# A change to a kernel

A Trainium2 kernel in raw Bass. Each change is traced through the code before it is run; then its result is given, and at the end why.

## The inputs

From the reference program:

~~~python
D_MODEL = 1024
BATCH = 1
SEQ = 256
DEPTH = 1
CHUNK = 64
EPS = 1e-6
D_CONV = D_MODEL
CONV_K = 31
SSM_EXPAND = 2
D_INNER = SSM_EXPAND * D_MODEL
SSM_HEADDIM = 64
SSM_HEADS = D_INNER // SSM_HEADDIM
SSM_GROUPS = 4
SSM_HPG = SSM_HEADS // SSM_GROUPS
SSM_STATE = 128
SSM_CONV_K = 4
N_BRANCHES = 2
IN_GLU = 2 * D_CONV
IN_Z = D_INNER
IN_XBC = D_INNER + 2 * SSM_GROUPS * SSM_STATE
IN_DT = SSM_HEADS
IN_GATE = N_BRANCHES * D_MODEL
D_IN_PROJ = IN_GLU + IN_Z + IN_XBC + IN_DT + IN_GATE
MOE_GROUPS = 8
MOE_EXPERTS_PER_GROUP = 8
N_EXPERTS = MOE_GROUPS * MOE_EXPERTS_PER_GROUP
MOE_TOP_K = 2
D_FF_EXPERT = D_MODEL // 2
MOE_BLOCK = 128
DEPTH_2 = 2
MLA_HEADS = 8
MLA_NOPE = 64
MLA_ROPE = 32
MLA_QK = MLA_NOPE + MLA_ROPE
MLA_V = 64
MLA_Q_RANK = 384
MLA_KV_RANK = 256
ROPE_BASE = 10000.0
Q_BLOCK = 128
GLA_HEADS = 4
GLA_DK = 64
GLA_DV = 128
GLA_GATE_RANK = 16
GLA_TAU = 16.0
GLA_CHUNK = 64
S5_CH = 512
S5_GROUP = 16
S5_GROUPS = S5_CH // S5_GROUP
S5_STATE = 64
def setup_inputs(seed=0):
    out = dict(first_inputs(seed))
    for name, value in second_inputs(seed + 1).items():
        if name != "x":
            out[name + "_2"] = value
    return out
def setup_inputs(seed=0):
    import zlib
    import numpy as np
    out = dict(_drawn_inputs(seed))
    spreads = {}
    factors = {'norm1_g': 7.474,
     'cv_dw_b': 8.0,
     'cv_ln_g': 8.0,
     'cv_ln_b': 8.0,
     'ssm_conv_b': 8.0,
     'd_skip': 99.575,
     'ssm_norm_g': 8.0,
     'b_grp': 8.0,
     'b_er': 7.026,
     'norm1_g_2': 2.864,
     'mla_q_norm_g_2': 8.0,
     'mla_kv_norm_g_2': 8.0,
     'mla_q_head_g_2': 8.0,
     'mla_k_head_g_2': 8.0,
     'gla_b_gate_2': 2.951,
     'gla_out_g_2': 5.898,
     's5_lam_re_2': 64.0,
     's5_lam_im_2': 16.573,
     's5_b_re_2': 31.744,
     's5_b_im_2': 31.768,
     's5_c_re_2': 32.36,
     's5_c_im_2': 32.544,
     's5_log_dt_2': 21.202,
     's5_b_glu_2': 58.622,
     'gate_b_2': 8.0,
     'norm2_g_2': 4.143}
    for name, (base, spread) in spreads.items():
        noise = np.random.default_rng([zlib.crc32(name.encode()), seed]).standard_normal(out[name].shape)
        drawn = base * np.exp(spread * noise) if base else spread * noise
        out[name] = jnp.asarray(drawn.astype(out[name].dtype))
    for name, factor in factors.items():
        out[name] = (out[name] * factor).astype(out[name].dtype)
    return out
~~~

## The kernel

This version passes the check below. Parts that the changes do not touch are left out, as marked.

~~~python
from contextlib import ExitStack
import numpy as np
import concourse.bass as bass
from concourse import mybir
F32 = mybir.dt.float32
I32 = mybir.dt.int32
U32 = mybir.dt.uint32
F32R = mybir.dt.float32r
ALU = mybir.AluOpType
ACT = mybir.ActivationFunctionType
AX = mybir.AxisListType
D = 1024
T = 256
# ... lines 14 to 17 left out
NMORE = NBLK - NEAR
# ... lines 19 to 27 left out
PAR = [("c", 8), ("bada", 48), ("n1g", 8), ("cw", 248), ("cb", 8), ("lng", 8), ("lnb", 8), ("sw", 96), ("sb", 24),
       ("dtb", 1), ("alog", 1), ("dsk", 16), ("sng", 16), ("n2g", 8), ("fg", 8)]
# ... lines 30 to 33 left out
CONST = [("ident", 128), ("ones", 128), ("amask", 128), ("lmask", 128), ("before", 128), ("iota", 256), ("upto", 64),
         ("kthr", 8), ("shift", 1), ("m64", 64), ("first", 2), ("id32", 32), ("cos", 32), ("sin", 32), ("index", 1)]
ROWS = [("brt", 72), ("qhg0", 96), ("khg0", 96), ("qhg1", 96), ("khg1", 96)]
def offsets(table):
    at, out = 0, {}
    for name, width in table:
        out[name] = (at, width)
# ... lines 41 to 46 stand in the diff
    "mm_pt": ("mm_x", 24), "mm_spread": ("mm_rt", 2), "ginv": ("tail", 24), "mm_q": ("x_turned", 8),
    "cut_high": ("fallen", 32), "cut_low": ("pos", 2), "oc_high": ("logits", 1), "oc_low": ("dst", 2),
    "mid_mean": ("neg", 2), "mid_inverse": ("dv", 2), "out_half": ("group_sum", 2), "demodulated": ("asg", 2), "ff_high": ("high", 16), "ff_low": ("low", 16), "mm_ff": ("mm_tail", 24),
# ... lines 50 to 52 left out
    "gqk": ("mod", 12), "h_mid": ("mu", 1), "h_out": ("n1_scaled", 8), "uc_sum": ("pads", 2), "head_sum": ("pads", 3), "expert_end0": ("par", 16), "expert_end1": ("x", 16), "expert_end2": ("const", 16), "hid_low": ("rest", 1), "hid_sq": ("taps", 8), "hid_sum": ("cs_parts", 1),
# ... lines 54 to 56 left out
class Line:
    def __init__(self, e, sem):
        self.e, self.sem, self.count, self.last = e, sem, {}, None
# ... lines 60 to 66 left out
    def done(self, ins, sem=None):
        sem = self.sem if sem is None else sem
        n = self.count[sem.name] = self.count.get(sem.name, 0) + 1
        ins.then_inc(sem, 1)
        self.last = (sem, n)
        return self.last
class Ring:
    def __init__(self, e, banks, named, emptied):
        self.e, self.banks, self.open, self.named, self.emptied = e, list(banks), set(), named, emptied
    def take(self, name):
        b = next(b for b in self.banks if b not in self.open)
# ... lines 78 to 87 left out
class Kernel:
    def __init__(self, nc, ctx, a, out):
# ... lines 90 to 93 left out
        self.pb = single + [self.pair[:, i, :] for i in range(2)] + [ctx.enter_context(nc.psum_tensor(f"pb{i}", [128, 512], F32)) for i in range(4, 8)]
# ... lines 95 to 98 left out
        self.par_t, self.const_t, self.rows_t = self.sb("par", [128, pn]), self.sb("const", [128, cn]), self.sb("rows", [128, rn])
        self.par = lambda name: self.par_t[:, po[name][0]:po[name][0] + po[name][1]]
# ... lines 101 to 107 left out
            self.ring = first.enter_context(nc.sbuf_tensor("ring", [128, NSLOT, 4096], F32))
            self.ar = first.enter_context(nc.sbuf_tensor("ar", [128, 93, 256], F32))
        self.raw = self.sb("raw", [128, 2, 4096], F32R)
        self.parts = self.sb("parts", [128, 4, 4096], F32R)
# ... lines 112 to 116 left out
        self.held, self.bank = {}, {}
    def sb(self, name, shape, dt=F32):
        return self.ctx.enter_context(self.nc.sbuf_tensor(name, shape, dt))
    def s(self, name):
        name = AFTER[name][0] if name in AFTER else name
        if name not in self.sems:
            self.sems[name] = self.ctx.enter_context(self.nc.semaphore(f"s_{name}"))
        return self.sems[name]
    def at(self, name, n):
        return self.s(name), AFTER[name][1] + n if name in AFTER else n
# ... lines 127 to 132 left out
    def slot(self, i, shape):
# ... lines 134 to 159 left out
        ins = e.matmul(k.pb[SUMS][:, tt:tt + 1], k.tiles(85 + g % 2, 1)[:, 0, 128 * tt:128 * tt + 128], k.con("ones")[:, 0:1],
                       start=(first and tt == 0), stop=(last and tt == 1))
# ... lines 162 to 168 left out
    at = ADDED[name]
# ... lines 170 to 175 left out
    at, sums = ADDED[name], k.tiles(89, 1)[:, 0, :]
# ... lines 177 to 185 left out
def group_square(k, o, m, x):
    if m % 4 == 0 and m >= 8:
        o.e.wait_ge(*k.at("group_summed", m // 4 - 1))
    elif m % 4 and m >= 3:
        before = m - 2 if (m - 2) % 4 else m - 3
        o.e.wait_ge(*k.at("group_added", 3 * (before // 4) + before % 4))
# ... lines 192 to 234 left out
        for _ in range(fills_at(p)):
# ... lines 236 to 252 left out
def mixer_slot(k, e, what, i, shape):
    n = LOADS.index((what, i))
    e.wait_ge(*k.at(f"slot{n % 4}", 16 * (n // 4 + 1)))
    return k.slot(n % 4, shape)
def mixer_sp(k, e):
    a, w_in = k.a, k.a["w_in"]
    e.dma_start(k.par_t[:, :], a["par"]).then_inc(k.s("par"), 16)
    e.dma_start(k.h[:, :, :], a["xT"].rearrange("(k p) n -> p k n", p=128)).then_inc(k.s("x"), 16)
    e.dma_start(k.const_t[:, :], a["const"]).then_inc(k.s("const"), 16)
    for n, (what, i) in enumerate(LOADS):
        if n >= 4:
            e.wait_ge(*mixer_used(k, *LOADS[n - 4]))
        c0 = {"ada": 512 * i, "a": 512 * i, "b": 1024 + 512 * i, "x": 4096 + 512 * i, "dt": 0, "f": 2048 + 512 * i if i < 4 else 5152 + 512 * i}[what]
        wide = 128 if what == "dt" else 512
        w = {"ada": a["w_ada"], "dt": a["w_dt"]}.get(what, w_in)
        e.dma_start(k.slot(n % 4, [128, 8, wide]), w_tile(w, 0, 8, c0, c0 + wide)).then_inc(k.s(f"slot{n % 4}"), 16)
    for n, (what, i) in enumerate(TAIL_LOADS):
        if n < 2:
            e.wait_ge(*mixer_used(k, *last_in_slot(n)))
        else:
            e.wait_ge(*k.at("low", 2 * n - 2))
# ... lines 274 to 276 left out
        e.dma_start(k.slot(n % 2, [128, 16, 256] if what == "ssm" else [128, 8, 512]), src).then_inc(k.s(f"raw{n % 2}"), 16)
    e.wait_ge(*k.at("mm_tail", 8))
    e.dma_start(k.flat(33, 576).rearrange("p (k n) -> p k n", n=72), a["w_rt"].rearrange("(k p) n -> p k n", p=128)).then_inc(k.s("w_rt"), 16)
# ... lines 280 to 306 left out
        e.matmul(p, wh, both, start=first, stop=False)
        return e.matmul(k.pb[b][:, 0:T], wl, xh, start=False, stop=False)
    e.matmul(k.pb[b][:, 0:T], wl, xh, start=False, stop=False)
    return e.matmul(p, wh, both, start=False, stop=True)
def split_parts(k, j):
    i = LOADS.index(SPLIT[j]) % 4
    low, high = (k.raw[:, i, :] if i < 2 else k.parts[:, i - 2, :]), k.parts[:, 2 + j % 2, :]
    return k.slot(i, [128, 8, 512]), low.rearrange("p (k n) -> p k n", k=8), high.rearrange("p (k n) -> p k n", k=8)
def split_high(k, o, j, half):
    raw, low, high = split_parts(k, j)
    n = LOADS.index(SPLIT[j])
    o.e.wait_ge(*k.at(f"slot{n % 4}", 16 * (n // 4 + 1)))
# ... lines 319 to 323 left out
def split_low(k, o, j, half):
    raw, low, high = split_parts(k, j)
# ... lines 326 to 331 left out
def ada_rows(k, e, ring, blk):
    w = mixer_slot(k, e, "ada", blk, [128, 8, 512])
    b = ring.take(("ada", blk))
    for i in range(4):
        for g in range(4):
            kt, c0 = 4 * (g // 2) + i, 256 * (g % 2)
# ... lines 338 to 344 left out
        ins = e.matmul(k.pb[b][:, i:4:2], k.scratch(17, 256)[:, 128 * i:128 * i + 128], k.con("first"), start=True, stop=True)
    ins.then_inc(k.s("ada_columns"), 1)
    ring.until(b, *k.at("mod", blk + 1))
def mixer_pe(k, e, emptied):
    m_ = Mix(k)
    n1, uc, xa, z = m_.n1, m_.uc, m_.xa, m_.z
    ring = Ring(e, [0, 1, 2, 3, 4, 5, 6], k.bank, emptied)
# ... lines 352 to 359 left out
    def product(name, w, c0, cols=128):
        b = ring.take(name)
        return b, k.group(e, k.pb[b][0:cols, 0:T], [(w[:, i, c0:c0 + cols], rhs[i]) for i in range(8)])
    def projection(what, blk, i):
# ... lines 364 to 373 left out
        _, wl, wh = split_parts(k, j)
# ... lines 375 to 399 left out
    b, ins = product(("dt", 0), mixer_slot(k, e, "dt", 0, [128, 8, 128]), 0)
# ... lines 401 to 412 left out
        b, ins = product(("f", n), w, 128 * (n % 4))
        ins.then_inc(k.s("mm_f"), 1)
        ring.until(b, *k.at("zg", n + 1))
    for _ in range(FIRST_FILLS):
# ... lines 417 to 420 left out
        ins = k.turn(e, k.pb[b][:, 32 * i:32 * i + 32], x, 32)
# ... lines 422 to 487 left out
        (wl, wh), (xl, xh) = w, x
# ... lines 489 to 500 left out
    for j in range(8):
        e.wait_ge(*k.at("low", 2 * j + 2))
# ... lines 503 to 508 left out
        for i in range(cols):
# ... lines 510 to 517 left out
            if n == 18:
                logits = ring.take(("logits", 0))
                e.wait_ge(*k.at("w_rt", 16))
# ... lines 521 to 532 left out
def mixer_ac(k, e, o):
    m_ = Mix(k)
    n1, uc, xa, z, g = m_.n1, m_.uc, m_.xa, m_.z, m_.g
    e.wait_ge(*k.at("par", 16))
# ... lines 537 to 586 left out
    o.done(o.after().activation(m_.ex, m_.ex, ACT.Exp, scale=-1.0))
    o.done(o.after().activation(m_.ea, k.par("alog"), ACT.Exp))
    o.done(o.after().activation(m_.ex, m_.ex, ACT.Ln, bias=1.0), k.s("ln1p"))
# ... lines 590 to 604 left out
    def decay(h):
        lbuf, bc = m_.lb[h % 6], k.pb[k.bank["cs", h // 2]][:, 256 * (h % 2):256 * (h % 2) + 256]
        c0, c1, cr = (m_.col[:, x + h:x + h + 1] for x in (64, 96, 128))
# ... lines 608 to 617 left out
    for _ in range(FIRST_FILLS):
# ... lines 619 to 626 left out
        for _ in range(fills_at(p - 1) if p else 0):
# ... lines 628 to 637 left out
    for _ in range(fills_at(PAIRS)):
# ... lines 639 to 675 left out
def tail_high(k, o, j):
    shape = tail_shape(j)
    slot, landed = tail_raw(j)
    raw, (low, high) = k.slot(slot, [128] + shape), halves(k, j, shape)
    o.e.wait_ge(*k.at(f"raw{slot}", landed))
# ... lines 681 to 691 left out
def tail_low(k, o, j):
    shape = tail_shape(j)
    raw, (low, high) = k.slot(tail_raw(j)[0], [128] + shape), halves(k, j, shape)
    s = shape[0] // 2
    for i in range(2):
        o.e.wait_ge(*k.at("high", 2 * j + i + 1))
        o.done(o.e.tensor_tensor(low[:, s * i:s * i + s, :], raw[:, s * i:s * i + s, :], high[:, s * i:s * i + s, :].bitcast(F32), ALU.subtract), k.s("low"))
def mixer_ve(k, e, o):
# ... lines 700 to 707 left out
    def ada_add(blk):
        e.wait_ge(*k.at("ada_columns", blk + 1))
        c0 = 4 * blk
        o.done(o.after().tensor_tensor(k.mod[:, c0:c0 + 4], k.pb[k.bank["mod", blk]][:, 0:4], k.par("bada")[:, c0:c0 + 4], ALU.add), k.s("mod"))
    e.wait_ge(*k.at("par", 16))
# ... lines 713 to 728 left out
        for _ in range(min(n, ready[0] - taps[0])):
# ... lines 730 to 873 left out
    for j in range(8):
# ... lines 875 to 877 left out
        if j == 7:
            e.wait_ge(*k.at("w_rt", 16))
# ... lines 880 to 911 left out
        self.at, self.f = 0, k.flat(8, 1280)
# ... lines 913 to 940 left out
ORDER = [(q, r, j) for q in range(NBLK // 4) for r in range(3) for j in range(4) if (q, j) != (DOUBLE, 1)]
# ... lines 942 to 947 left out
def matrix_home(k, n, kt):
    where, at = HOMES[n % MATRICES]
    home = k.ring[:, at, :] if where == "ring" else k.flat(at, 4096)
# ... lines 951 to 961 left out
def all_quads(k, e, quad, behind=None):
    for q in range(QUADS):
        if q == QUADS - 1:
            e.wait_ge(*k.at("table", 2))
            count = e.value_load(k.tab[0:1, NMORE:NMORE + 1], min_val=0, max_val=NMORE)
# ... lines 967 to 976 left out
def moe_sp(k, e):
    a = k.a
    held = {}
    def used(n):
        q, r, _ = ORDER[n]
# ... lines 982 to 991 left out
    def quad(q):
# ... lines 993 to 1000 left out
        for r, name in enumerate(("w1", "w3", "w2")):
            kt = 8 if r < 2 else 4
            rows = [slice(0, kt // 2), slice(kt // 2, kt)] if in_halves(q, r) else [slice(0, kt)]
            for half, part in enumerate(rows):
                for j in range(4):
# ... lines 1006 to 1016 left out
                    home = matrix_home(k, n, kt)[:, part, :]
                    landed = k.s(matrix_landed(n, half)[0])
                    if q < NEAR // 4:
                        e.dma_start(home, src).then_inc(landed, 16)
                    else:
                        e.dma_start(home, src, cond=filled[j]).then_inc(landed, 16)
    all_quads(k, e, quad)
def moe_pe(k, e, emptied):
    v = Moe(k)
    emptied[SUMS] = k.at("root", ROOT["h"] + 1)
    ring = Ring(e, [0, 1, 2, SUMS], k.bank, emptied)
# ... lines 1028 to 1031 left out
        ins = k.turn(e, k.pb[lg][:, 72 * tt:72 * tt + 72], v.rl[0:72, 128 * tt:128 * tt + 128], 72)
    ins.then_inc(k.s("logits_turned"), 1)
    ring.until(lg, *k.at("lg", 3))
    for tt in range(2):
        for half in range(2):
# ... lines 1037 to 1039 left out
            ins.then_inc(k.s("n2_turned"), 1)
# ... lines 1041 to 1050 left out
    k.group(e, k.pb[more][0:64, 0:1], [(v.asg[:, i, :], ones[:, 0:1]) for i in range(2)]).then_inc(k.s("counted"), 1)
    def count_more(step):
        p = k.pb[more]
        e.wait_ge(*k.at("blocks", step))
        if step == 1:
            e.matmul(p[0:64, 2:5], k.con("upto")[0:64, :], v.nb, start=True, stop=True)
            e.matmul(p[0:64, 5:8], ones[0:64, 0:64], v.nb, start=True, stop=True).then_inc(k.s("counted"), 1)
        elif step == 2:
            e.matmul(p[0:64, 8:9], k.con("upto")[0:64, :], v.pick[:, 0:1], start=True, stop=True)
            e.matmul(p[0:64, 9:10], ones[0:64, 0:64], v.pick[:, 1:2], start=True, stop=True).then_inc(k.s("counted"), 1)
        else:
            e.matmul(p[0:1, 10:10 + NMORE], k.con("index")[0:64, :], v.cmp, start=True, stop=True)
            e.matmul(p[:, PLACES:PLACES + 64], ones[0:64, :], v.dg, start=True, stop=True).then_inc(k.s("counted"), 1)
# ... lines 1064 to 1152 left out
def moe_ac(k, e, o):
# ... lines 1154 to 1160 left out
    for n in range(4):
        e.wait_ge(*k.at("n2_turned", n + 1))
# ... lines 1163 to 1194 left out
def moe_ve(k, e, o):
# ... lines 1196 to 1200 left out
    o.done(e.tensor_tensor(k.misc[:, 20:28], k.par("fg"), k.par("n1g0"), ALU.mult))
    o.done(e.tensor_tensor(squared_gain(k), k.par("fg"), k.par("fg"), ALU.mult))
    e.wait_ge(*k.at("root", ROOT["h"] + 1))
    o.done(e.reciprocal(v.inv, v.root), k.s("inverse"))
    both = range(2)
# ... lines 1206 to 1253 left out
    def count_more(step):
        p = k.pb[k.bank["count", 0]]
        e.wait_ge(*k.at("counted", step + 1))
# ... lines 1257 to 1261 left out
            o.done(e.tensor_scalar(v.nb[:, 2:3], v.nb[:, 0:1], 1.5, None, ALU.is_gt), k.s("blocks"))
# ... lines 1263 to 1268 left out
            o.done(o.after().tensor_tensor(v.pick[:, 1:2], v.pick[:, 0:1], v.nb[:, 0:1], ALU.mult), k.s("blocks"))
# ... lines 1270 to 1295 left out
    def quad(q):
# ... lines 1297 to 1301 left out
        row = o.done(o.after().tensor_scalar(v.row, place, 128.0 * q, None, ALU.subtract))
# ... lines 1303 to 1353 left out
    o.done(e.tensor_copy(final_norm(k), inv))
def final_norm(k):
    return k.tiles(92, 1)[:, 0, :]
# ... lines 1357 to 1361 left out
UNITS = [("cq0", (0, 512), 0, 128, "ve"), ("cq1", None, 128, 128, "ve"), ("cq2", None, 256, 128, "ac"), ("ckv0", None, 384, 128, "ac"),
         ("ckv1", (512, 928), 0, 128, "ac"), ("kpe0", None, 128, 32, "ve"), ("kpe1", None, 128, 32, "ve"), ("gq0", None, 160, 128, "ac"),
         ("gq1", None, 288, 128, "ac"),
         ("su0", (2096, 2608), 128, 128, "ac"), ("su1", None, 256, 128, "ac"), ("su2", None, 384, 128, "ac"), ("gr3", None, 0, 128, "ac"),
         ("su3", (2608, 2736), 0, 128, "ac"),
         ("gk0", (928, 1184), 0, 128, "ac"), ("gk1", None, 128, 128, "ac"),
         ("gv0", (1184, 1696), 0, 512, "ve"), ("gv1", None, 0, 512, "ve"),
         ("lr", (1696, 2096), 0, 16, "ve"), ("gr0", None, 16, 128, "ac"), ("gr1", None, 144, 128, "ac"), ("gr2", None, 272, 128, "ac")]
# ... lines 1370 to 1375 stand in the diff
    n = sum(u[4] == on for u in UNITS)
    return f"unit_{on}", l * n + sum(u[4] == on for u in UNITS[:i + 1])
# ... lines 1378 to 1380 left out
class Units:
    def __init__(self, parts, behind=0):
        self.parts, self.behind, self.asked, self.n = parts, behind, 0, 0
    def more(self, count):
        self.asked += count
        while self.n < self.asked - self.behind:
            self.n += next(self.parts)
    def settle(self):
        while self.n < self.asked:
            self.n += next(self.parts)
    def upto(self, name):
        self.asked = max(self.asked, AT[name] + 1)
        while self.n <= AT[name]:
            self.n += next(self.parts)
PHASES = [("squares", 0), ("sums", 0), ("roots", 0), ("latent", 0)]
for _t in range(2):
    PHASES += [(_p, _t) for _p in ("project", "heads", "head_roots", "rope_q", "turn_q", "rope_k", "turn_k", "keep_k")]
# ... lines 1398 to 1419 left out
    at = sum(FIRST_BRANCH[:step])
    return range(at, at + FIRST_BRANCH[step]) if step >= 0 else range(0)
class Layer:
    def __init__(self, k, l):
# ... lines 1424 to 1445 left out
        self.at = k.scratch(17, 512).rearrange("p (b n) -> p b n", b=2)
# ... lines 1447 to 1455 left out
        names = ("lr", "st", "a", "b", "kr", "r", "th", "dn", "e", "s1", "sh", "re", "im", "m2", "cr", "ci", "u", "w")
        self.p = {n: f[:, 16 * i:16 * i + 16] for i, n in enumerate(names)}
# ... lines 1458 to 1463 stand in the diff
        self.both = [both_halves(k, 56 + m if m < 24 else m - 24, 24 + m) for m in range(32)]
        self.relu, self.hsq = k.tiles(80, 2), k.tiles(82, 2)
def unit_place(v, name):
    for x in ("cq", "ckv", "gq", "gk", "gr", "su"):
        if name.startswith(x) and name[len(x):].isdigit():
            to = {"cq": v.cq, "ckv": v.ckv, "gq": v.gq, "gk": v.gk, "gr": v.gr, "su": v.su}[x]
            return to[:, int(name[len(x):]), :], ACT.Silu if x == "gr" else ACT.Copy
    return {"kpe0": v.kpe[:, 0, :], "kpe1": v.kpe[:, 1, :], "gv0": v.gv[:, 0, :], "gv1": v.gv[:, 1, :], "lr": v.lr[0:16, :]}[name], None
CUTS = [("w_br_s5_2", 0, 1, [4, 1024])]
def as_parts(k, i, shape):
    x = k.raw[:, i, :] if i < 2 else k.parts[:, i - 2, :]
    return x.rearrange("p (k n) -> p k n", k=shape[0])
def cut_high(k, o, l, b):
    name, raw, high, shape = CUTS[b]
    i, count = k.held[l, name]
    o.e.wait_ge(*k.at(f"layer_slot{i}", count))
    o.e.wait_ge(*k.at("mm_branch", 24 * l + 8))
    s = shape[0] // 2
    for half in range(2):
        o.done(o.e.activation(as_parts(k, high, shape)[:, s * half:s * half + s, :], k.slot(raw, [128] + shape)[:, s * half:s * half + s, :], ACT.Copy), k.s("cut_high"))
def cut_low(k, o, l, b):
    name, raw, high, shape = CUTS[b]
    s = shape[0] // 2
    for half in range(2):
# ... lines 1488 to 1493 stand in the diff
def ff_source(a, l, j):
    if j < 2:
# ... lines 1496 to 1500 left out
class Slots:
    def __init__(self, k, l):
        self.k, self.l, self.count = k, l, [0] * 4
        self.free = [None] * 4
    def load(self, e, name, i, shape, src, used):
        if self.free[i] is not None:
            e.wait_ge(*self.k.at(*self.free[i]))
        self.count[i] += 16
        e.dma_start(self.k.slot(i, shape), src).then_inc(self.k.s(f"layer_slot{i}"), 16)
        self.k.held[self.l, name] = (i, self.count[i])
        self.free[i] = used
def unit_done(l, i):
    return "mm_unit", l * NUNIT + i + 1
def layer_sp(k, e, l, slots):
# ... lines 1515 to 1518 left out
    def columns(name, i):
        at = AT[name]
        c0, c1 = UNITS[at][1]
        last = next((n for n in range(at + 1, NUNIT) if UNITS[n][1]), NUNIT) - 1
        slots.load(e, name, i, [128, 8, c1 - c0], w_tile(a["w_in_2"][l], 0, 8, c0, c1), unit_done(l, last))
# ... lines 1524 to 1528 left out
    columns("su0", 2)
    slots.load(e, "wq", 3, [128, 3, 768], w_tile(a["mla_w_uq_2"][l], 0, 3, 0, 768), ("mm_kv", 4 * l + 4))
    slots.load(e, "wk", 0, [128, 2, 1024], w_tile(a["mla_w_ukv_2"][l], 0, 2, 0, 1024), ("mm_kv", 4 * l + 4))
    columns("su3", 1)
# ... lines 1533 to 1544 left out
    slots.load(e, "raw", 3, [128, 8, 512], ff_source(a, l, 0), ("ff_low", 2 * (NSPLIT * l + 1)))
    branch(1, 2, ("mm_branch", 24 * l + 16))
    branch(2, 0, ("mm_branch", 24 * l + 24))
    for j in range(1, NSPLIT):
# ... lines 1549 to 1552 left out
        e.dma_start(k.slot(j % 2, [128, 8, 512]), ff_source(a, l, j)).then_inc(k.s(f"ff_raw{j % 2}"), 16)
def layer_pe(k, e, l, emptied_by):
    v = Layer(k, l)
    n = v.n
    ring, s5_ring, mla_ring = (Ring(e, banks, k.bank, emptied_by) for banks in ([0, 1], [2, 3], [5, 6, 7]))
    def landed(name, shape):
        i, count = k.held[l, name]
        e.wait_ge(*k.at(f"layer_slot{i}", count))
        return k.slot(i, shape)
    def unit_parts():
        for i, (name, cols, at, wide, on) in enumerate(UNITS):
            if cols:
                w = landed(name, [128, 8, cols[1] - cols[0]])
            b = ring.take(("unit", l, i))
            if i < NLEAD:
# ... lines 1568 to 1571 left out
                sem, count = emptied(name, l)
                ring.until(b, *k.at(sem, count))
# ... lines 1574 to 1576 left out
                yield 1
                continue
            if i == NLEAD:
# ... lines 1580 to 1585 stand in the diff
            else:
                ins = k.group(e, k.pb[b][0:wide, 0:T], [(w[:, j, at:at + wide], n[:, j, :]) for j in range(8)])
            ins.then_inc(k.s("mm_unit"), 1)
            sem, count = emptied(name, l)
            ring.until(b, *k.at(sem, count))
            yield 1
    units = Units(unit_parts())
    def project(tt, hb, what):
        ts, at = slice(128 * tt, 128 * tt + 128), 4 * l + 2 * tt + hb
        b = mla_ring.take((what, at))
        if what == "q":
            w = landed("wq", [128, 3, 768])
            k.group(e, k.pb[b][:, 0:384], [(v.cq[:, j, ts], w[:, j, 384 * hb:384 * hb + 384]) for j in range(3)]).then_inc(k.s("mm_q"), 1)
            mla_ring.until(b, *k.at("qm", at + 1))
        else:
            w = landed("wk", [128, 2, 1024])
# ... lines 1602 to 1642 left out
    def main(phase, i):
# ... lines 1644 to 1657 left out
        elif phase == "turn_q":
# ... lines 1659 to 1751 left out
        both = [s5_ring.take(("s5_in", 16 * l + 2 * u + q)) for q in range(2)]
        both = sorted(both)
# ... lines 1754 to 1784 left out
    def branch(br, m, ring):
        name, x = BRANCHES[br][0], (v.oa, v.ob, v.oc)[br]
        w, at = None if br == 2 else landed(name, [128, 4, 1024]), 24 * l + 8 * br + m
        e.wait_ge(*k.at(("oa", "ob", "oc")[br], (4 * l + 4, 2 * l + 2, l + 1)[br]))
        b = ring.take(("branch", at))
        if br == 2:
            wl, wh = (as_parts(k, s, CUTS[0][3]) for s in CUTS[0][1:3])
# ... lines 1792 to 1809 left out
    ring = wide
# ... lines 1811 to 1813 left out
    def halved_product(b, j, i, x, first, last, late=None, late_from=0):
        wl, wh = halves(k, j, [8, 512])
        c0 = 128 * i
# ... lines 1817 to 1824 left out
    for j in range(10):
        e.wait_ge(*k.at("ff_low", 2 * (NSPLIT * l + j + 1)))
        for i in range(4):
# ... lines 1828 to 1832 left out
            else:
                wl, wh = halves(k, j, [8, 512])
# ... lines 1835 to 1843 left out
    for half in range(2):
        bs = [wide.take(("ff2", 8 * l + 4 * half + i)) for i in range(4)]
        for kb in range(4):
# ... lines 1847 to 1849 left out
            wl, wh = halves(k, j, [8, 512])
# ... lines 1851 to 1868 left out
def ff_raw(k, e, l, j):
    if j == 0:
        i, count = k.held[l, "raw"]
        e.wait_ge(*k.at(f"layer_slot{i}", count))
# ... lines 1873 to 1876 left out
    raw, (low, high) = ff_raw(k, o.e, l, j), halves(k, j, [8, 512])
# ... lines 1878 to 1886 left out
def ff_low(k, o, l, j):
    raw, (low, high) = ff_raw(k, o.e, l, j), halves(k, j, [8, 512])
    for i in range(2):
        o.e.wait_ge(*k.at("ff_high", 2 * (NSPLIT * l + j) + i + 1))
        o.done(o.e.tensor_tensor(low[:, 4 * i:4 * i + 4, :], raw[:, 4 * i:4 * i + 4, :], high[:, 4 * i:4 * i + 4, :].bitcast(F32), ALU.subtract), k.s("ff_low"))
def space_steps_ac(k, e, o, l, part):
    p = Layer(k, l).p
    if part == 0:
        o.done(o.after().activation(p["st"], k.par(f"ldt{l}"), ACT.Exp), k.s("s5_step"))
# ... lines 1896 to 1900 left out
def space_steps_ve(k, e, o, l, part):
    p, li = Layer(k, l).p, k.par(f"lim{l}")
# ... lines 1903 to 1908 left out
    if part == 0:
        ts_(p["lr"], k.par(f"lre{l}"), -1e-4, None, ALU.min, ALU.bypass)
# ... lines 1911 to 1914 left out
        ts_(p["kr"], p["kr"], ROUND, None, ALU.subtract, ALU.bypass)
# ... lines 1916 to 1936 left out
    elif part == 4:
# ... lines 1938 to 1943 left out
        tt_(p["ci"], p["u"], p["w"], ALU.subtract)
        tt_(p["ci"], p["ci"], p["m2"], ALU.mult)
def layer_ac(k, e, o, l):
# ... lines 1947 to 1950 left out
    def unit_parts():
        for i, (name, cols, at, wide, on) in enumerate(UNITS):
            if on == "ac":
                e.wait_ge(*k.at("mm_unit", NUNIT * l + i + 1))
                acc = k.pb[k.bank["unit", l, i]][:, 0:T]
                if name.startswith("gate"):
# ... lines 1957 to 1962 left out
                    elif m == 23:
                        e.wait_ge(*k.at("mm_gate", l + 1))
                    o.done(e.activation(v.gate[m], acc, ACT.Sigmoid, bias=k.par(f"gateb{l}")[:, m:m + 1]), k.s("unit_ac"))
# ... lines 1966 to 1971 stand in the diff
        if phase == "squares":
            o.after()
# ... lines 1974 to 1976 left out
        elif phase == "roots":
# ... lines 1978 to 1985 left out
        elif phase in ("rope_k", "keep_k"):
            n = 0 if phase == "rope_k" else 1
            for hb in range(2):
# ... lines 1989 to 1991 left out
                o.done(e.activation((v.qt, v.kt)[n][0:96, 4 * hb:4 * hb + 4, 128 * i:128 * i + 128], p, ACT.Copy), k.s("qkt"))
# ... lines 1993 to 2030 left out
        o.done(o.after(t).activation(s, s, ACT.Sin, scale=6.283185))
        o.done(e.activation(c, c, ACT.Sin, scale=-6.283185, bias=k.quarter), k.s("waves"))
# ... lines 2033 to 2057 left out
    for m in range(4):
        o.done(e.activation(v.oc_high[:, m, :], v.oc[:, m, :], ACT.Copy), k.s("oc_high"))
    cut_high(k, o, l, 0)
    for m in range(8):
        e.wait_ge(*k.at("mg", 16 * l + 8 + m + 1))
        o.done(e.activation(v.mgh[:, m, :], v.mg[:, m, :], ACT.Copy), k.s("mg_high"))
    for j in range(NSPLIT):
# ... lines 2065 to 2072 left out
        for i in range(4):
            m = 4 * j + i
            if j < 2:
# ... lines 2076 to 2078 left out
                o.done(e.activation(v.nh[:, m, :], v.n[:, m, :], ACT.Copy), k.s("n_high"))
            elif j < 10:
# ... lines 2081 to 2084 left out
                o.done(e.activation(v.relu[:, m % 2, :], k.pb[k.bank["ff", 72 * l + 8 + m]][:, T:2 * T], ACT.Copy), k.s("relu"))
                for n in ([m - 1] if m else []) + ([31] if m == 31 else []):
                    e.wait_ge(*k.at("hid_sq", 32 * l + n + 1))
                    o.done(e.activation(v.high[n], v.hsq[:, n % 2, :], ACT.Copy), k.s("hid_high"))
            elif j in (13, 17):
# ... lines 2090 to 2093 left out
                o.done(e.activation(v.relu[:, m % 2, :], k.pb[k.bank["ff2", 8 * l + m]][:, T:2 * T], ACT.Copy), k.s("out_half"))
# ... lines 2095 to 2097 left out
                o.done(e.activation(v.gh[:, m, :], k.h[:, m, :], ACT.Identity, scale=k.par("n1g1")[:, m:m + 1]), k.s("gh"))
# ... lines 2099 to 2101 left out
    if l:
        for n in range(4):
            if n % 2 == 0:
                e.wait_ge(*k.at("turned_out", n + 1))
                o.done(o.after().activation(out_tile(k, n), k.pb[k.bank["out", n]][:, :], ACT.Copy), k.s("out_ac"))
def out_tile(k, n):
    return k.flat(4 * (n // 2), 1024)[:, 512 * (n % 2):512 * (n % 2) + 512]
def layer_ve(k, e, o, l):
# ... lines 2110 to 2113 left out
    if l == 0:
        norm = v.norm
        o.done(o.after().tensor_tensor(norm, final_norm(k), inv, ALU.mult))
    o.after()
    def unit_parts():
        for i, (name, cols, at, wide, on) in enumerate(UNITS):
            if on == "ve":
                e.wait_ge(*k.at("mm_unit", NUNIT * l + i + 1))
                to, _ = unit_place(v, name)
# ... lines 2123 to 2130 left out
    if l:
        e.wait_ge(*k.at("gh", 16))
# ... lines 2133 to 2141 stand in the diff
        o.done(o.after().reciprocal(iv, rt))
        o.done(o.after().tensor_tensor(x, x, iv.unsqueeze(2).to_broadcast([128, 8, 96]), ALU.mult))
# ... lines 2144 to 2152 left out
        o.done(o.after(t2).tensor_tensor(x1, r[0], r[1], ALU.subtract))
# ... lines 2154 to 2160 left out
    def main(phase, i):
        if phase == "latent":
# ... lines 2163 to 2168 left out
            o.after()
            for n in range(3):
# ... lines 2171 to 2176 stand in the diff
                if i:
                    e.wait_ge(*k.at("mm_turn", 8 * l + 4))
                e.wait_ge(*k.at("mm_q", at + 1))
                o.done(e.tensor_copy(v.qm[:, hs, :], k.pb[k.bank["q", at]][:, 0:384].rearrange("p (h n) -> p h n", h=4)), k.s("qm"))
                pv = k.pb[k.bank["kv", at]][:, :].rearrange("p (h n) -> p h n", h=4)
# ... lines 2182 to 2187 stand in the diff
                o.done(o.after().tensor_reduce(v.sm[:, 32 * n:32 * n + 8], v.sq, AX.X, ALU.add), k.s("head_sum"))
        elif phase == "rope_q":
            rope(i, 0, v.qm, f"qhg{l}")
# ... lines 2191 to 2212 left out
        elif phase == "prob":
# ... lines 2214 to 2218 left out
            if i == 0:
                e.wait_ge(*k.at("mm_gate", l + 1))
                b = k.pb[k.bank["gate_in", l]]
                for n in range(2):
                    o.done(e.tensor_scalar(v.bc[:, n, :], b[:, 256 * n:256 * n + 256], k.par(f"glab{l}")[:, n:n + 1], None, ALU.add), k.s("gate_in"))
        elif phase == "exp" and i == 3:
            after_unit(k, e, l, "gr2")
# ... lines 2226 to 2231 left out
        elif phase == "keep_p":
# ... lines 2233 to 2238 left out
            if i == 0:
                e.wait_ge(*k.at("gate_ln", l + 1))
                o.done(o.after().scalar_tensor_tensor(v.x, v.bc, 0.0, v.x, ALU.min, ALU.subtract))
# ... lines 2242 to 2284 left out
        elif phase == "ob":
            for n in range(2):
                hs = slice(2 * n, 2 * n + 2)
                e.wait_ge(*k.at("mm_spread", 2 * l + n + 1))
                o.done(e.scalar_tensor_tensor(v.ob[:, hs, :].rearrange("p h n -> p (h n)"), v.gr[:, hs, :].rearrange("p h n -> p (h n)"), k.par(f"gog{l}"),
                                              k.pb[k.bank["spread", 2 * l + n]][:, :], ALU.mult, ALU.mult), k.s("ob"))
    def fraction(u):
        s, c = v.sn[u % 2], v.cs[u % 2]
        e.wait_ge(*k.at("angle", 2 * (8 * l + u + 1)))
        o.done(o.after().tensor_scalar(c, s, ROUND, ROUND, ALU.add, ALU.subtract))
        o.done(o.after().tensor_tensor(s, s, c, ALU.subtract), k.s("fraction"))
    def demodulate(u):
# ... lines 2297 to 2308 left out
        o.done(o.after(t2).tensor_tensor(v.pi, v.pi, v.sy, ALU.subtract))
# ... lines 2310 to 2312 left out
        done = []
# ... lines 2314 to 2323 left out
        o.done(o.after(t2).tensor_tensor(v.sy, v.sy, c, ALU.mult), k.s("scanned"))
    def s5_y(g):
        e.wait_ge(*k.at("mm_out", 8 * l + 2 * g + 2))
# ... lines 2327 to 2333 stand in the diff
            demodulate(u)
        elif step == "scan":
            scan(u)
# ... lines 2337 to 2350 left out
    o.done(o.after(t1).scalar_tensor_tensor(v.ct[1], wide[1], -1.0, wide[2], ALU.mult, ALU.subtract), k.s("s5_c"))
    o.done(o.after(t2).tensor_tensor(v.ct[0], v.ct[0], wide[0], ALU.subtract), k.s("s5_c"))
    def branch(br, m):
        at = 24 * l + 8 * br + m
# ... lines 2355 to 2367 left out
    def mg_low(m):
        e.wait_ge(*k.at("mg_high", 8 * l + m + 1))
        o.done(e.tensor_tensor(v.mgl[:, m, :], v.mg[:, m, :], v.mgh[:, m, :].bitcast(F32), ALU.subtract), k.s("mg_low"))
    ff_low(k, o, l, 0)
    for m in range(4):
        e.wait_ge(*k.at("oc_high", 4 * l + m + 1))
        o.done(e.tensor_tensor(v.oc_low[:, m, :], v.oc[:, m, :], v.oc_high[:, m, :].bitcast(F32), ALU.subtract), k.s("oc_low"))
# ... lines 2375 to 2384 left out
    def hid_low(m):
        e.wait_ge(*k.at("hid_high", 32 * l + m + 1))
        return o.done(e.tensor_tensor(v.low[m], v.hsq[:, m % 2, :], v.high[m].bitcast(F32), ALU.subtract), k.s("hid_low"))
    def n_low(m):
        e.wait_ge(*k.at("n_high", 8 * l + m + 1))
        o.done(e.tensor_tensor(v.nl[:, m, :], v.n[:, m, :], v.nh[:, m, :].bitcast(F32), ALU.subtract), k.s("n_low"))
    low_done = [None, None]
    for j in range(NSPLIT):
# ... lines 2393 to 2405 left out
        for i in range(4):
            m = 4 * j + i
            if j < 2:
                e.wait_ge(*k.at("mm_ff", 72 * l + m + 1))
                t = o.done(e.tensor_tensor(k.h[:, m, :], k.pb[k.bank["ff", 72 * l + m]][:, 0:T], k.h[:, m, :], ALU.add), k.s("h_mid"))
                o.done(o.after(t).tensor_scalar(v.n[:, m, :], k.h[:, m, :], k.par(f"n2g{l}")[:, m:m + 1], None, ALU.mult), k.s("n_mid"))
# ... lines 2412 to 2443 left out
def layer_po(k, e, l):
# ... lines 2445 to 2448 left out
    for i, part in enumerate(("re", "im")):
        sb, sc = k.a[f"s5b_{part}{l}"], k.a[f"s5c_{part}{l}"]
        for par in range(2):
            for q in range(4):
                p0 = 32 * q + 16 * par
                e.dma_start(v.bt[i][p0:p0 + 16, :, 64 * par:64 * par + 64], sb.rearrange("(t q) i p -> q i t p", q=8)[2 * q + par]).then_inc(k.s("s5_bc"), 16)
            e.dma_start(v.ct[i][64 * par:64 * par + 64, :, 16 * par:16 * par + 16], sc.rearrange("(s g) p i -> g p s i", g=2)[par]).then_inc(k.s("s5_bc"), 16)
# ... lines 2456 to 2460 left out
def build(nc, a, out):
    with ExitStack() as ctx:
        k = Kernel(nc, ctx, a, out)
        with nc.Block() as block:
            @block.sync
            def _(e):
# ... lines 2467 to 2474 left out
            def _(e):
# ... lines 2476 to 2481 left out
            def _(e):
# ... lines 2483 to 2488 left out
            def _(e):
# ... lines 2490 to 2495 left out
            def _(e):
# ... lines 2497 to 2522 left out
    for name, (at, width) in offsets(PAR)[0].items():
        table[:cols[name].shape[0], at:at + width] = cols[name]
    line = np.zeros((1, sum(w for _, w in ROWS)), np.float32)
    for name, (at, width) in offsets(ROWS)[0].items():
# ... lines 2527 to 2563 left out
~~~

## The check

Each version is built for the chip and then run in the instruction-level simulator with its race detector on. The run must end, and the outputs must be finite and agree with the reference within bounds. A version can fail by a data race, a semaphore race, a deadlock, NaN or inf, wrong values, a read of memory that it has not written, or a refusal by the build. The simulator fills memory that was never written with NaN and refuses most reads of bytes that still belong to an earlier tile.

## Change 1, to the kernel above

~~~diff
--- before.py
+++ after.py
@@ -41,6 +41,7 @@
         at += width
     return out, at
 AFTER = {
+    "front_high": ("counted", 4), "front_low": ("blocks", 3), "unit_high": ("n2_turned", 4), "unit_low": ("w_rt", 16),
     "gss": ("hg", 9), "st": ("logits_turned", 1), "mm_state": ("place", 2),
     "mm_branch": ("ada_columns", 12), "mm_gate": ("ada_rows", 12), "mm_glu": ("cb", 4), "mm_in": ("cs_row", 16), "mm_inner": ("dt_turned", 1),
     "mm_intra": ("mean_sum", 1), "mm_ket": ("mixed", 32), "mm_kv": ("mm_a", 8), "mm_o": ("mm_b", 8), "mm_out": ("mm_dt", 1), "mm_outer": ("mm_f", 32),
@@ -1370,6 +1371,9 @@
 UNITS += [(f"gate{m}", (2736 + 128 * m, 3248 + 128 * m) if m % 4 == 0 else None, 128 * (m % 4), 128, "ac") for m in range(24)]
 AT = {u[0]: i for i, u in enumerate(UNITS)}
 NUNIT = len(UNITS)
+FRONT = ["gq0", "gq1", "su0", "su1", "su2", "gr3", "su3", "gr0", "gr1", "gr2"]
+FRONT_HOME = [0, 1, 2, 0, 1, 2, 0, 1, 0, 1]
+FRONT_BEHIND = {"ckv0": [0, 1, 2], "gq0": [3], "gq1": [4], "su0": [5], "su1": [6], "gv1": [7, 8], "gr0": [9]}
 def emptied(name, l):
     i = AT[name]
     on = UNITS[i][4]
@@ -1458,6 +1462,7 @@
         self.p["mag"], self.p["ph"] = k.misc[:, 32:48], k.misc[:, 48:64]
         self.mg, self.tmp, self.mgl, self.mgh = k.tiles(41, 8), k.tiles(28, 2), k.act[:, 60:68, :], k.act[:, 68:76, :]
         self.nh, self.nl = k.act[:, 8:16, :], k.act[:, 16:24, :]
+        self.fh, self.fl = k.act[:, 41:49, :], k.act[:, 49:57, :]
         self.oc_high, self.oc_low = k.act[:, 33:37, :], k.act[:, 16:20, :]
         self.high = [k.act[:, 24 + m, :] for m in range(32)]
         self.low = [k.act[:, (56 + m if m < 24 else m - 24), :] for m in range(32)]
@@ -1488,6 +1493,25 @@
         rows = slice(s * half, s * half + s)
         o.e.wait_ge(*k.at("cut_high", 2 * l + half + 1))
         o.done(o.e.tensor_tensor(as_parts(k, raw, shape)[:, rows, :], k.slot(raw, [128] + shape)[:, rows, :], as_parts(k, high, shape)[:, rows, :].bitcast(F32), ALU.subtract), k.s("cut_low"))
+def front_parts(k, l, s):
+    i = AT[FRONT[s]]
+    name, (c0, c1) = next(UNITS[n][0:2] for n in range(i, -1, -1) if UNITS[n][1])
+    at, (slot, count) = UNITS[i][2], k.held[l, name]
+    both = [x.rearrange("p (k n) -> p k n", k=8)[:, :, at:at + 128]
+            for x in (k.ring[:, slot, 0:8 * (c1 - c0)], (k.raw[:, slot, :] if slot < 2 else k.parts[:, slot - 2, :])[:, 0:8 * (c1 - c0)])]
+    home = FRONT_HOME[s]
+    high = k.raw[:, 0, 2048 + 1024 * home:3072 + 1024 * home] if home < 2 else k.parts[:, 1, 2304:3328]
+    return both + [high.rearrange("p (k n) -> p k n", k=8), (f"layer_slot{slot}", count)]
+def front_high(k, o, l, s):
+    raw, _, high, landed = front_parts(k, l, s)
+    o.e.wait_ge(*k.at(*landed))
+    before = [FRONT[t] for t in range(s) if FRONT_HOME[t] == FRONT_HOME[s]]
+    o.e.wait_ge(*k.at(*unit_done(l, AT[before[-1] if before else "ckv0"])))
+    o.done(o.e.activation(high, raw, ACT.Copy), k.s("unit_high"))
+def front_low(k, o, l, s):
+    raw, low, high, _ = front_parts(k, l, s)
+    o.e.wait_ge(*k.at("unit_high", len(FRONT) * l + s + 1))
+    o.done(o.e.tensor_tensor(low, raw, high.bitcast(F32), ALU.subtract), k.s("unit_low"))
 BRANCHES = (("w_br_mla_2", 0), ("w_br_gla_2", 1), ("w_br_s5_2", 2))
 NSPLIT = 18
 FF_GROUPS = [4, 8] + [8 + 4 * (i + 1) for i in range(8)] + [40 + 4 * (i + 1) for i in range(8)]
@@ -1580,6 +1604,16 @@
                 for j in range(8):
                     e.wait_ge(*k.at("n_in", 8 * l + j + 1))
                     ins = e.matmul(k.pb[b][0:wide, 0:T], w[:, j, at:at + wide], n[:, j, :], start=(j == 0), stop=(j == 7))
+            elif name in FRONT:
+                s = FRONT.index(name)
+                _, wl, wh, _ = front_parts(k, l, s)
+                e.wait_ge(*k.at("unit_low", len(FRONT) * l + s + 1))
+                for j in range(8):
+                    if s == 0:
+                        e.wait_ge(*k.at("front_low", 8 * l + j + 1))
+                    e.matmul(k.pb[b][:, 0:T], wh[:, j, :], v.fh[:, j, :], start=(j == 0), stop=False)
+                    e.matmul(k.pb[b][:, 0:T], wl[:, j, :], v.fh[:, j, :], start=False, stop=False)
+                    ins = e.matmul(k.pb[b][:, 0:T], wh[:, j, :], v.fl[:, j, :], start=False, stop=(j == 7))
             elif name[:-1] in ("kpe", "gv"):
                 ts = slice(128 * int(name[-1]), 128 * int(name[-1]) + 128)
                 ins = k.group(e, k.pb[b][:, 0:wide], [(n[:, j, ts], w[:, j, at:at + wide]) for j in range(8)])
@@ -1966,6 +2000,11 @@
                 else:
                     to, func = unit_place(v, name)
                     o.done(e.activation(to, acc, func), k.s("unit_ac"))
+                if name == "cq2":
+                    for j in range(8):
+                        o.done(e.activation(v.fh[:, j, :], v.n[:, j, :], ACT.Copy), k.s("front_high"))
+            for s in FRONT_BEHIND.get(name, ()):
+                front_high(k, o, l, s)
             yield 1
     units = Units(unit_parts(), behind=1)
     def main(phase, i):
@@ -2133,9 +2172,10 @@
     for i in range(8):
         o.done(e.tensor_tensor(v.n[:, i, :], v.gh[:, i, :], norm, ALU.mult), k.s("n_in"))
     units.upto("cq1")
-    if l == 0:
-        for m in range(8):
-            o.done(e.scalar_tensor_tensor(k.h[:, m, :], k.h[:, m, :], k.par("fg")[:, m:m + 1], final_norm(k), ALU.mult, ALU.mult), k.s("h_final"))
+    for i in range(8):
+        e.wait_ge(*k.at("front_high", 8 * l + i + 1))
+        o.done(e.tensor_tensor(v.fl[:, i, :], v.n[:, i, :], v.fh[:, i, :].bitcast(F32), ALU.subtract), k.s("front_low"))
+    front_low(k, o, l, 0)
     def rope(tt, i, x, g):
         rt, iv = v.sm[:, 32 * i + 8:32 * i + 16], v.sm[:, 32 * i + 16:32 * i + 24]
         e.wait_ge(*k.at("head_root", 4 * l + 2 * tt + i + 1))
@@ -2171,6 +2211,13 @@
                 o.done(e.scalar_tensor_tensor(v.cq[:, n, :], v.cq[:, n, :], k.par(f"qng{l}")[:, n:n + 1], inv, ALU.mult, ALU.mult), k.s("latent"))
             for n in range(2):
                 o.done(e.scalar_tensor_tensor(v.ckv[:, n, :], v.ckv[:, n, :], k.par(f"kvg{l}")[:, n:n + 1], v.linv, ALU.mult, ALU.mult), k.s("latent"))
+            front_low(k, o, l, 6)
+        elif phase == "roots":
+            front_low(k, o, l, 5)
+        elif (phase, i) == ("turn_q", 0):
+            front_low(k, o, l, 7)
+        elif (phase, i) == ("keep_k", 0):
+            front_low(k, o, l, 8)
         elif phase == "heads":
             for hb in range(2):
                 at, hs = 4 * l + 2 * i + hb, slice(4 * hb, 4 * hb + 4)
@@ -2182,6 +2229,8 @@
                 e.wait_ge(*k.at("mm_kv", at + 1))
                 o.done(e.tensor_copy(v.km[:, hs, 0:64], pv[:, :, 0:64]))
                 o.done(e.tensor_copy(v.v[:, i, hs, :], pv[:, :, 64:128]), k.s("v"))
+            if i:
+                front_low(k, o, l, 9)
             o.done(e.tensor_copy(v.km[:, :, 64:96], v.kpe[:, i, :].unsqueeze(1).to_broadcast([128, 8, 32])))
             for n, x in enumerate((v.qm, v.km)):
                 o.done(o.after().tensor_tensor(v.sq, x, x, ALU.mult))
@@ -2327,7 +2376,14 @@
         o.done(e.scalar_tensor_tensor(v.oc[:, g, :], v.su[:, g, :], k.par(f"s5d{l}")[:, g:g + 1], k.pb[4][:, 0:T], ALU.mult, ALU.add), k.s("s5_y"))
     def space(step, u):
         if step == "make" and u == 0:
+            front_low(k, o, l, 1)
+            front_low(k, o, l, 2)
             fraction(0)
+            if l == 0:
+                for m in range(8):
+                    o.done(e.scalar_tensor_tensor(k.h[:, m, :], k.h[:, m, :], k.par("fg")[:, m:m + 1], final_norm(k), ALU.mult, ALU.mult), k.s("h_final"))
+            front_low(k, o, l, 3)
+            front_low(k, o, l, 4)
         elif step == "demod":
             if u in (2, 4, 6):
                 s5_y(u // 2 - 1)
~~~

### Trace

1. Hunks in order.
 - `AFTER`: `front_high` follows `counted` from 4, `front_low` follows `blocks` from 3, `unit_high` follows `n2_turned` from 4, `unit_low` follows `w_rt` from 16.
 - Constants `FRONT` (10 units), `FRONT_HOME`, `FRONT_BEHIND`.
 - `Layer`: `fh` = act tiles 41 to 48, `fl` = act tiles 49 to 56.
 - `front_parts`, `front_high`, `front_low`: raw weight in a ring slot, low part in `raw`/`parts` of that slot, high part in three homes of 1024 floats.
 - `layer_pe`: front units become three matmuls per j.
 - `layer_ac`: 8 copies `n` to `fh` at `cq2`, plus the high copies.
 - `layer_ve`: `h_final` moves into `space("make", 0)`; `fl` and ten `front_low` calls are added.

2. Do the semaphore bases equal their final counts? `counted` gets one increment from the asg group and one from each of three `count_more` steps, 4. `blocks` is waited for at 1, 2 and 3. `n2_turned` is incremented in a 2 by 2 loop, 4. `w_rt` is one DMA, 16. The DMA page of the Trainium skill states that only the full 16 means landed; VectorE waited for `w_rt` 16 in the mixer before it adds `unit_low`. ScalarE waited for `n2_turned` 4 before it adds `unit_high`. ScalarE adds `front_high` only after waiting for `mm_unit` of `cq2`, which PE issues behind its last `counted`; VectorE's waits on `counted` lie before its `n_in`. The bases agree.

3. Per layer counts. `front_high` has 8, waited for at `8 * l + i + 1`: 1, 8 and 16. `front_low` has 8, waited for at `8 * l + j + 1`. `unit_high` and `unit_low` have 10 each, waited for at `10 * l + s + 1`. ScalarE produces s = 0, 1, 2 at `ckv0`, 3 at `gq0`, 4 at `gq1`, 5 at `su0`, 6 at `su1`, 7 and 8 at `gv1`, 9 at `gr0`. `gv1` is a "ve" unit, yet the `for s` loop stands outside `if on == "ac"`, so it still runs. The order is 0 to 9.

4. VectorE order: s = 0 after `cq1`, then 1 to 4 in make 0, 5 in roots, 6 in latent, 7 in turn_q 0, 8 in keep_k 0, and 9 in heads with i = 1. By `PHASES`, roots, latent, turn_q 0, keep_k 0 and heads 1 ascend. Whether make 0 precedes roots depends on the schedule loops, which are left out. The printed phases fit an ascending order.

5. `Line.done` counts from 0 for each line, so for `unit_high`, `unit_low` and `front_high` the pair kept in `last` is short by 4, 16 and 4. Does an `o.after()` directly behind one lose a needed wait?
 - VectorE `fraction(0)` follows s = 2 with `last` = (`w_rt`, 3), already met. Its operand `s` is ordered by the `angle` wait, and its second operation follows a plain `done`.
 - Heads: a plain `tensor_copy` into `km` follows s = 9, so `last` is that copy.
 - Rope after turn_q 0 waits for `head_root`, then reads `rt`; `iv` follows on its own count.
 - Latent after roots: the printed code calls `o.after()` again before its products, behind left-out lines that form the inverse.
 - ScalarE squares: `o.after()` must cover `cq2` and the `ckv` results. `ckv1` has no entry in `FRONT_BEHIND`, so if the units run to `ckv1` first, `last` is a `unit_ac` pair. The call that runs the units is left out.
 No printed consumer depends on a shortened pair.

6. `fh` and `fl` data. ScalarE reads `v.n` after `mm_unit` of `cq2`; `cq0` waited for all `n_in`, so `n` is written. VectorE waits for `front_high` i+1 before subtracting. PE waits for `front_low` j+1 at s = 0, and that also covers `fh` j. Later units follow on PE's queue. Layer 1's rewrite comes after `cq2` of layer 1 on PE, behind all layer 0 matmuls. The other names on act tiles 41 to 56 include `high` (24 to 55), written as `hid_high` after `gr2`; the remaining layout is left out.

7. High homes. Home 0 holds s = 0, 3, 6, 8; home 1 holds 1, 4, 7, 9; home 2 holds 2, 5. For s = 3 the wait is `mm_unit` of `gq0`, for s = 4 of `gq1`, for s = 5 of `su0`, for s = 6 (home 0) of `su1`, for s = 8 of `su3`, for s = 9 of `gr0`. Each last reader has finished. The first use waits for `ckv0`, which follows every earlier PE read of `raw` and `parts`.

8. Low homes. `su0` is in slot 2: `parts[:, 0, 0:4096]`. `su3` is in slot 1: `raw[:, 1, 0:1024]`, after `gq1` has been read, because its load waits for that unit. The slot of `ckv1` is left out; with 416 columns its low view takes 3328 floats. `raw[:, 0, 2048:4096]` holds homes 0 and 1, so a front unit in slot 0 would collide. The printed loads give slot 0 to `wk`, slot 1 to `su3`, slot 2 to `su0`, slot 3 to `wq`; those of `lr` are left out. Were it slot 3, home 2 would be touched, but ScalarE has by then waited for `gk1`, past `gr3`, before s = 7.

9. Raw slots: reloading waits for the last unit's `mm_unit`; that matmul waited for `unit_low`, so both readers of the raw weights are done. `front_low` has no slot wait, but `unit_high` implies it. Views: `gq0` at 160 to 287 of 416, `su2` at 384 to 511 of 512, `gr2` at 272 to 399 of 400. All stay inside.

10. Deadlock? VectorE blocks on `front_high` after `cq1`; ScalarE needs only `mm_unit` of `cq2`. s = 0 needs `mm_unit` of `ckv0`, which precedes any front unit. s = 3 needs `gq0` done, hence `unit_low` 1 and the evacuation of `kpe0` by VectorE. s = 4 needs `gq1`, with `kpe1` evacuated. If make 0 stood before those VectorE units, it would hang. The order of the units against space is left out; no printed line closes a cycle.

11. `h_final`: it reads `h`, `fg` and `final_norm` (tile 92). `n_in` of layer 0 has already waited for its `gh` reads, and the next printed user of `h` is `h_mid`, later on VectorE. No printed line overwrites tile 92 in between.

12. Operands: ScalarE writes F32R from an F32 ring, VectorE subtracts with `bitcast(F32)`, and PE takes F32R on both sides. Start is only at j = 0 of the first product and stop only at the last, so each bank has one group. The dropped low by low term is negligible beside the high part.

13. Forecast: the riskiest new access is the reuse of high homes, closed by the `unit_done` wait in `front_high`. What stays open is the left-out schedule around make 0 and the tile map. The printed lines show no fault, so a pass is expected.

Verdict before the run: it passes the check (chance of passing: 66 in 100).

### Result

The version passed the check.

## Why change 1 passed

A near version deadlocked:

~~~text
DeadlockException: Deadlock detected!
simulate(): machine quiescent with 57 timeline(s) still parked — deadlock:
  core 0 I-17078: parked on SemWait { wait: SyncWait { sync_type: semaphore, id: 129, ant_name: Some("s_n2_turned"), wait_mode: sem_ge_imm, wait_value: Some(12), wait_reg: None }, receive_overhead_ns: 7 }
  core 0 I-20563: parked on SemWait { wait: SyncWait { sync_type: semaphore, id: 151, ant_name: Some("s_dt"), wait_mode: sem_ge_imm, wait_value: Some(3), wait_reg: None }, receive_overhead_ns: 8 }
[cut]
~~~

From that version to this one:

~~~diff
--- before.py
+++ after.py
@@ -2004,6 +2004,6 @@
                     for j in range(8):
                         o.done(e.activation(v.fh[:, j, :], v.n[:, j, :], ACT.Copy), k.s("front_high"))
-                for s in FRONT_BEHIND.get(name, ()):
-                    front_high(k, o, l, s)
+            for s in FRONT_BEHIND.get(name, ()):
+                front_high(k, o, l, s)
             yield 1
     units = Units(unit_parts(), behind=1)
~~~

The easiest break was production of high parts 7 and 8. `FRONT_BEHIND` hangs both on `"gv1"`, which `UNITS` marks `"ve"`. In the passing version `for s in FRONT_BEHIND.get(name, ()):` stands outside `if on == "ac":`, so ScalarE visits `gv1` and issues them without evacuating that unit.

The near version indented this loop under the `if`. It then issued s = 0 to 6 and skipped 7 and 8. `"unit_high": ("n2_turned", 4)` gives the semaphore at most 4 + 7 = 11. VectorE's `front_low(k, o, l, 7)` in `turn_q` 0 waits for 4 + 8 = 12, exactly the message's `s_n2_turned` with `wait_value: Some(12)`; layer 1 would ask for 22, so this is layer 0.

The next producer cannot help. s = 9 is behind `gr0`, and ScalarE first waits for `gr0`'s `mm_unit`. PE issues that product only after `unit_low` for s = 7, which is the subtraction VectorE is stuck at. The `s_dt` wait is likely another engine held downstream; its printed lines do not identify it.

The deciding rule comes from the code: a counted wait needs its increments issued on every path. The message confirms the count.

On a chip. No chip run of this version is shown, and a pass in the simulator leaves that open.

The trace in hindsight. Step 3 decided it: `gv1` is a "ve" unit, yet the loop "still runs", giving order 0 to 9. Recounted, the home waits of step 7, the bases of step 2 and the view widths of step 8 agree with the code.
Step 6's "`cq0` waited for all `n_in`" is a guess: the printed wait is under `if i == NLEAD`, and `NLEAD` is left out. Step 8 says the slot of `ckv1` is left out, yet ties slot 1 to `gq1`; that too is unsupported. Step 11's "`n_in` of layer 0 has already waited for its `gh` reads" is not shown by a `gh` wait: the printed `e.wait_ge(*k.at("gh", 16))` stands under `if l:`, so it runs only for layer 1, and the lines that write `gh` for layer 0 are left out. Steps 4, 10 and 11 rest on the left-out schedule and tile map. The pass settles, in the simulator only, the placing of make 0, the slots and the shortened `last` pairs.

To carry over. When work for one engine is attached to entries of a table shared by two engines, check that the loop issuing it also runs for entries marked for the other engine. Then count its increments against the largest value waited for.
